# A change to a kernel

A Trainium2 kernel in raw Bass. Each change is traced through the code before it is run; then its result is given, and at the end why.

## The inputs

From the reference program:

~~~python
D_MODEL = 1024
BATCH = 1
SEQ = 1024
DEPTH = 2
DEC_BATCH = 8
DEC_SEQ = 1
PAST_LEN = 2048
PAGE_SIZE = 128
N_MIXERS = 2
N_ATTN_LAYERS = (DEPTH + 1) // 2
N_CONV_LAYERS = DEPTH // 2
N_HEADS = 16
HEAD_DIM = D_MODEL // N_HEADS
CONV_WIDTH = 3
D_FF = -(-8 * D_MODEL // (3 * 256)) * 256
Q_BLOCK = 128
RMS_EPS = 1e-6
FORGET_BIAS_INIT = 3.0
NEG_INF = -1e30
kernel_name = "fox_shortconv_hybrid_step"
_drawn_inputs = setup_inputs
def setup_inputs(seed: int = 0) -> dict:
    key = jax.random.key(seed)
    ks = jax.random.split(key, 24)
    n_pages = PAST_LEN // PAGE_SIZE
    n_used = DEC_BATCH * n_pages
    n_pool = n_used + (n_used + 3) // 4
    f32 = jnp.float32
    nrm = lambda k, shape, scale: jax.random.normal(k, shape, f32) * scale
    page_table = jax.random.permutation(ks[6], n_pool)[:n_used].reshape(DEC_BATCH, n_pages).astype(jnp.int32)
    return {
        "x_prompt": nrm(ks[0], (BATCH, SEQ, D_MODEL), 1.0),
        "x_sample": nrm(ks[1], (DEC_BATCH, DEC_SEQ, D_MODEL), 1.0),
        "cache_k": nrm(ks[2], (N_ATTN_LAYERS, n_pool, PAGE_SIZE, N_HEADS, HEAD_DIM), 1.0),
        "cache_v": nrm(ks[3], (N_ATTN_LAYERS, n_pool, PAGE_SIZE, N_HEADS, HEAD_DIM), 1.0),
        "cache_logf": jax.nn.log_sigmoid(FORGET_BIAS_INIT + nrm(ks[4], (N_ATTN_LAYERS, n_pool, PAGE_SIZE, N_HEADS), 1.0)),
        "state_conv": nrm(ks[5], (N_CONV_LAYERS, DEC_BATCH, CONV_WIDTH - 1, D_MODEL), 1.0),
        "page_table": page_table,
        "norm_mix": 1.0 + nrm(ks[7], (DEPTH, D_MODEL), 0.02),
        "norm_ffn": 1.0 + nrm(ks[8], (DEPTH, D_MODEL), 0.02),
        "w_ffn_in": nrm(ks[9], (DEPTH, D_MODEL, 2 * D_FF), D_MODEL ** -0.5),
        "w_ffn_out": nrm(ks[10], (DEPTH, D_FF, D_MODEL), D_FF ** -0.5),
        "norm_final": 1.0 + nrm(ks[11], (D_MODEL,), 0.02),
        "attn_w_qkvf": nrm(ks[12], (N_ATTN_LAYERS, D_MODEL, 3 * D_MODEL + N_HEADS), D_MODEL ** -0.5),
        "attn_b_f": FORGET_BIAS_INIT + nrm(ks[13], (N_ATTN_LAYERS, N_HEADS), 0.1),
        "attn_w_o": nrm(ks[14], (N_ATTN_LAYERS, D_MODEL, D_MODEL), D_MODEL ** -0.5),
        "conv_w_in": nrm(ks[15], (N_CONV_LAYERS, D_MODEL, 3 * D_MODEL), D_MODEL ** -0.5),
        "conv_kernel": nrm(ks[16], (N_CONV_LAYERS, CONV_WIDTH, D_MODEL), CONV_WIDTH ** -0.5),
        "conv_w_out": nrm(ks[17], (N_CONV_LAYERS, D_MODEL, D_MODEL), D_MODEL ** -0.5),
    }
def setup_inputs(seed=0):
    import zlib
    import numpy as np
    out = dict(_drawn_inputs(seed))
    spreads = {}
    factors = {}
    for name, (base, spread) in spreads.items():
        noise = np.random.default_rng([zlib.crc32(name.encode()), seed]).standard_normal(out[name].shape)
        drawn = base * np.exp(spread * noise) if base else spread * noise
        out[name] = __import__('jax').numpy.asarray(drawn.astype(out[name].dtype))
    for name, factor in factors.items():
        out[name] = (out[name] * factor).astype(out[name].dtype)
    return out
~~~

## The kernel

This version passes the check below. Parts that the changes do not touch are left out, as marked.

~~~python
from contextlib import ExitStack, contextmanager
import concourse.bass as bass
from concourse import mybir
F32 = mybir.dt.float32
F32R = mybir.dt.float32r
BF16 = mybir.dt.bfloat16
I32 = mybir.dt.int32
ALU = mybir.AluOpType
ACT = mybir.ActivationFunctionType
X_AXIS = mybir.AxisListType.X
P = 128
NEG_INF = -1e30
# ... lines 13 to 37 left out
):
    _, S, D = x_prompt.shape
    NSEQ = x_sample.shape[0]
    _, POOL, PAGE, H, DH = cache_k.shape
    NPG = page_table.shape[1]
    DFF = w_ffn_out.shape[1]
    T = S + NSEQ
    KT = D // P
    TT = S // P
    NB = 3
    TB = T // NB
    BANK = 512
    NPAIR = H // 2
    QS = DH ** -0.5
    NPAGES = NSEQ * NPG
    KSLOT, VSLOT = 3, 3
    HID = DFF // P
    CHUNKS = [6, 6, 5, 5]
    UNITS = [(7, 0), (7, 1), (6, 0), (6, 1), (5, 0), (5, 1), (4, 0), (4, 1), (3, 0), (2, 0), (1, 0), (0, 0)]
# ... lines 57 to 69 stand in the diff
    assert DH * 2 == P and NPG == 16 and NPAGES == P and sum(CHUNKS) == HID
    x_tok = x_prompt.rearrange("o (t p) d -> p (o t) d", p=P)
    x_smp = x_sample.rearrange("b o d -> (b o) d")
    k_pages = cache_k.rearrange("l g p h d -> (l g) p (h d)")
    v_pages = cache_v.rearrange("l g p h d -> (l g) p (h d)")
    logf_pages = cache_logf.rearrange("l g p h -> (l g) (p h)")
    w_qkvf = attn_w_qkvf.rearrange("l k n -> (l k) n")
    w_o = attn_w_o.rearrange("l k n -> (l k) n")
    w_cin = conv_w_in.rearrange("l k n -> (l k) n")
    w_cout = conv_w_out.rearrange("l k n -> (l k) n")
    w_in = [w_ffn_in[l, :, :] for l in range(2)]
# ... lines 81 to 89 left out
    with ctx:
# ... lines 91 to 112 left out
        ones = sb("ones", [P, P], F32)
# ... lines 114 to 117 left out
        s_bias = sb("s_bias", [P, H, NPAGES], F32, att)
# ... lines 119 to 129 left out
        pages_sb = sb("pages_sb", [1, NPAGES], I32, att)
        with ExitStack() as front:
# ... lines 132 to 141 left out
            lf = sb("lf", [P, PAGE * H], F32, front)
            lc = sb("lc", [P, PAGE * H], F32, front)
# ... lines 144 to 156 left out
            tot = sb("tot", [P, H], F32, front)
            mask_f = sb("mask_f", [P, P], F32, front)
        with ExitStack() as loop:
            vpage = sb("vpage", [P, VSLOT, D], F32, loop)
            kpage = sb("kpage", [P, KSLOT, D], F32, loop)
            q_bc = sb("q_bc", [P, D], F32, loop)
            s_raw = sb("s_raw", [P, NPG, H], F32, loop)
# ... lines 164 to 183 left out
            z = sb("z", [P, NPG + 1, H], F32, loop)
            ps = sb("ps", [P, NPG + 1, H], F32, loop)
# ... lines 186 to 219 left out
        lf_in = sem("lf_in")
# ... lines 221 to 251 left out
        lgt = sem("lgt")
        ncd = sem("ncd")
        q4d = [sem(f"q4d{r}") for r in range(3)]
# ... lines 255 to 261 left out
        lct = sem("lct")
# ... lines 263 to 297 left out
        kin = [sem(f"kin{n}") for n in range(KSLOT)]
        vin = [sem(f"vin{n}") for n in range(VSLOT)]
# ... lines 300 to 349 left out
        def phase(i, n):
            return (NSLOT * i + n - BASE) // PACE, (NSLOT * i + n - BASE) % PACE
# ... lines 352 to 355 left out
        def _(sp):
# ... lines 357 to 379 left out
            def load_q(n):
                if n > 0:
                    sp.wait_ge(w_lod[w_slot(n - 1)], w_count(n - 1))
                sp.dma_start(raw[0][:, :, :], w_tile(w_qkvf, 0, KT, n % 3 * D + n // 3 * P)).then_inc(w_raw[0], 16)
            def load_p(m):
                if m >= VSLOT:
                    sp.wait_ge(vfr, m - VSLOT + 1)
                sp.dma_start(vpage[:, m % VSLOT, :], w_qkvf[m % KT * P:(m % KT + 1) * P, m // KT * D:(m // KT + 1) * D])\
                  .then_inc(vin[m % VSLOT], 16)
            def page_id(n):
                return sp.value_load(pages_sb[0:1, bass.ds(n, 1)], min_val=0, max_val=POOL - 1)
            def load_k(n):
                if n >= KSLOT:
                    sp.wait_ge(kfr, n - KSLOT + 1)
                src = k_pages[bass.ds(page_id(n), 1), :, :].rearrange("a p n -> p (a n)")
                sp.dma_start(kpage[:, n % KSLOT, :], src).then_inc(kin[n % KSLOT], 16)
            def load_v(n):
                m = NPROJ + n
                sp.wait_ge(vfr, m - VSLOT + 1)
                src = v_pages[bass.ds(page_id(n), 1), :, :].rearrange("a p n -> p (a n)")
                sp.dma_start(vpage[:, m % VSLOT, :], src).then_inc(vin[m % VSLOT], 16)
            def load_query(b):
                if b > 0:
                    sp.wait_ge(kml, NPG * b)
                sp.dma_start(q_bc[:, :], q_spill[b:b + 1, :].to_broadcast([P, D])).then_inc(qbi, 16)
            load_q(0)
            sp.wait_ge(rsm, 1)
            sp.wait_ge(hst, 1)
            load_p(0)
            sp.wait_ge(vec_t, 1)
            load_p(1)
            load_p(2)
            for m in range(VSLOT, KT):
                load_p(m)
# ... lines 414 to 419 stand in the diff
            for g in range(KSLOT):
                load_k(g)
            sp.wait_ge(q4d[0], 1)
            for j in range(4):
                sp.dma_start(q_spill[:, 256 * j:256 * (j + 1)], qkv4[0][32 * j:32 * j + NSEQ, :]).then_inc(qsp, 16)
# ... lines 425 to 441 stand in the diff
                    sp.dma_start(dst[:, 256 * j:256 * (j + 1)], qkv4[r][32 * j:32 * j + NSEQ, :]).then_inc(out0, 16)
            def pair(i):
                for n in range(NSLOT):
                    if n == 1 and i < LAST:
                        load_q(3 * i + 5)
                    if n == 5 and i < LAST - 1:
                        load_q(3 * i + 6)
                    if n == 10 and i < LAST - 1:
                        load_q(3 * i + 7)
                    if i == LAST and n == 0:
                        wl[0].value = w_count(3 * NPAIR - 1) - 1
# ... lines 453 to 460 left out
                    if r == PACE - 1 and 1 <= b + 2 < NSEQ:
                        load_query(b + 2)
                    for g in range(NPAGES - KSLOT):
                        if KEY_AT[g] == slot:
                            load_k(g + KSLOT)
                    for m in range(NPROJ + NPAGES - VSLOT):
                        if VAL_AT[m] == slot:
                            if m + VSLOT < NPROJ:
                                load_p(m + VSLOT)
                            else:
                                load_v(m + VSLOT - NPROJ)
# ... lines 472 to 493 left out
            def ffn_loads(l):
                h0 = 0
                for n in CHUNKS:
                    with counted_loop(sp, 0, n, {wl[0]: 1, wl[1]: 1}) as j:
                        load_w(0, w_tile(w_in[l], 0, KT, j * P + h0 * P))
                        load_w(1, w_tile(w_in[l], 0, KT, j * P + (h0 * P + DFF)))
                    out_loads(w_out[l], h0 * P, n)
                    h0 += n
# ... lines 502 to 517 left out
        def _(gp):
# ... lines 519 to 521 left out
            def then(ins):
                ins.then_inc(po, 1)
                gp.wait_ge(po, steps.up())
            gp.memset(xs4[:, :], 0.0).then_inc(x_z, 1)
            gp.memset(eps[:, :], RMS_EPS)
            then(gp.memset(ones[:, :], 1.0))
            gp.affine_select(out=ident[:, :], in_=ones[:, :], compare_op=ALU.is_equal, fill=0.0, base=0,
                             pattern=[[-1, P]], channel_multiplier=1).then_inc(cst, 1)
            then(gp.memset(mask_f[:, :], 0.0))
            gp.affine_select(out=mask_f[:, :], in_=mask_f[:, :], compare_op=ALU.is_ge, fill=NEG_INF, base=0,
                             pattern=[[-1, P]], channel_multiplier=1).then_inc(cst, 1)
            then(gp.affine_select(out=suffix[:, :], in_=ones[:, :], compare_op=ALU.is_ge, fill=0.0, base=0,
                                  pattern=[[-1, P]], channel_multiplier=1))
            then(gp.affine_select(out=suffix[:, :], in_=suffix[:, :], compare_op=ALU.is_ge, fill=0.0, base=NPG - 1,
                                  pattern=[[NPG, NSEQ], [0, NPG]], channel_multiplier=-1))
            then(gp.affine_select(out=owner[:, :], in_=ones[0:NSEQ, :], compare_op=ALU.is_ge, fill=0.0, base=0,
                                  pattern=[[1, P]], channel_multiplier=-NPG))
            gp.affine_select(out=owner[:, :], in_=owner[:, :], compare_op=ALU.is_ge, fill=0.0, base=NPG - 1,
                             pattern=[[-1, P]], channel_multiplier=NPG).then_inc(cst, 1)
            then(gp.memset(sel_id[:, :], 0.0))
            for q in range(4):
                ins = gp.affine_select(out=sel_id[:, :], in_=sel_id[:, :], compare_op=ALU.not_equal, fill=1.0,
                                       base=-32 * q, pattern=[[-1, H]], channel_multiplier=1)
                if q < 3:
                    then(ins)
# ... lines 547 to 555 left out
            gp.tensor_scalar(negd[:, :], sel_id[:, 0:NSEQ], -1.0, -NEG_INF, ALU.add, ALU.mult).then_inc(mfd, 1)
            then(gp.memset(w_lo[0][:, :, :].bitcast(F32), 0.0))
# ... lines 558 to 560 left out
            gp.indirect_dma_start(out=lf[:, :], out_offset=None, in_=logf_pages,
                                  in_offset=bass.IndirectOffsetOnAxis(ap=page_col[:, 0:1], axis=0)).then_inc(lf_in, 16)
# ... lines 563 to 569 left out
            def add_squares(total, tile, first=False):
# ... lines 571 to 573 left out
                gp.tensor_tensor(total, total, tile, ALU.add).then_inc(sqa, 1)
# ... lines 575 to 582 left out
            def multiply(n):
                gp.wait_ge(kin[n % KSLOT], 16 * (n // KSLOT + 1))
                if n % NPG == 0:
                    gp.wait_ge(qbi, 16 * (n // NPG + 1))
                gp.tensor_tensor(kpage[:, n % KSLOT, :], kpage[:, n % KSLOT, :], q_bc[:, :], ALU.mult).then_inc(kml, 1)
# ... lines 588 to 590 left out
            def v_rows(i):
                gp.wait_ge(tkl, 2 * i + 2)
                gp.wait_ge(ktd, 16 * (i + 1))
                gp.tensor_tensor(tok[:, :, :].rearrange("p t (h d) -> p t h d", d=DH),
                                 v_pack[:, :, :, 0, :].bitcast(F32), v_pack[:, :, :, 1, :].bitcast(F32),
                                 ALU.add).then_inc(vtk, 1)
# ... lines 597 to 600 left out
            def sample_scores(b):
                gp.wait_ge(kfr, NPG * (b + 1))
                if b > 0:
                    gp.wait_ge(sa6, b)
                bias = s_bias[:, :, b * NPG:(b + 1) * NPG].rearrange("p h g -> p g h")
                gp.tensor_tensor(z[:, 0:NPG, :], s_raw[:, :, :], bias, ALU.add).then_inc(zad, 1)
            def multiply_for(slot):
                for n in range(NPAGES):
                    if KEY_AT[n] == slot:
                        multiply(n)
            multiply(0)
            low_q(2)
            multiply(1)
            low_query(0)
            multiply(2)
# ... lines 616 to 621 stand in the diff
                    slot = NSLOT * i + n
                    b, r = phase(i, n)
                    if n == 3:
                        v_rows(i)
                    if n == 1 and i < LAST:
                        low_q(3 * i + 4)
                    if n == 5 and i < LAST:
                        low_q(3 * i + 5)
                    if n == 10 and i < LAST - 1:
                        low_q(3 * i + 6)
                    if n == 13 and i < LAST:
                        low_keys(i + 1)
# ... lines 634 to 644 stand in the diff
                        gp.tensor_tensor(stile[:, :, :], stile[:, :, :],
                                         negd[:, :].unsqueeze(2).to_broadcast([P, NSEQ, H // 4]), ALU.add).then_inc(sn3, 1)
                    multiply_for(slot + 1)
            for i in range(NPAIR):
                pair(i)
            wh[0].value, wh[1].value = w_count(3 * NPAIR - 1), w_count(3 * NPAIR - 2)
            sq.value = sums.value = KT
            low(0)
            low(1)
            z3 = t2[:, 0:T]
            rsc = Count(rs)
            def out_lows(last=False, final=False):
# ... lines 657 to 662 left out
                if final:
                    gp.wait_ge(rs, rsc.up())
                    then(gp.memset(z3, 0.0))
# ... lines 666 to 698 left out
        def _(act):
# ... lines 700 to 703 left out
            def then(ins):
                ins.then_inc(ac, 1)
                act.wait_ge(ac, steps.up())
# ... lines 707 to 713 left out
            then(act.activation(junk[:, :], xs4[:, :], ACT.Square, accum_out=rstd4[:, 0:1]))
# ... lines 715 to 770 left out
            then(act.activation(et[:, :], zt[:, :], ACT.Abs))
# ... lines 772 to 819 left out
            def select(i):
                for h in range(2):
                    r = slice(h * DH, (h + 1) * DH)
                    ins = act.activation(sel[h][r, :], ones[r, :], ACT.Copy, scale=sel_id[r, 2 * i + h:2 * i + h + 1])
# ... lines 824 to 827 left out
            def sample_row(b):
                if b == 0:
                    act.wait_ge(sn4, 1)
                act.activation(z[:, NPG:NPG + 1, :], s_new[:, b:b + 1, :], ACT.Copy).then_inc(zrow, 1)
# ... lines 832 to 871 left out
            act.wait_ge(lgt, 2)
# ... lines 873 to 877 left out
            def sample_new():
                act.wait_ge(sn3, 1)
                for j in range(4):
                    r = slice(32 * j, 32 * (j + 1))
                    ins = act.activation(s_new[r, :, HQ * j:HQ * (j + 1)], stile[r, :, :], ACT.Copy)
                ins.then_inc(sn4, 1)
            def pair(i):
# ... lines 885 to 906 left out
                if i > 0:
                    store_output(i - 1, 0)
                sample(1)
                exponentials(i, 2)
                normalise(i, 7)
                sample(2)
                if not more:
                    high(0)
                exponentials(i, 3)
                total(i, 6)
                sample(3)
# ... lines 918 to 923 stand in the diff
                high_turned(i, 0)
                total(i, 5)
                store_values(i)
                sample(5)
                exponentials(i, 6)
                high_turned(i, 1)
                normalise(i, 5)
                sample(6)
                exponentials(i, 7)
                high_turned(i, 2)
                total(i, 4)
                sample(7)
                exponentials(i, 8)
                high_turned(i, 3)
                normalise(i, 4)
                sample(8)
                exponentials(i, 9)
                output_halves(i, 3)
# ... lines 942 to 949 stand in the diff
                    high(1)
                exponentials(i, 10)
                store_output(i, 3)
                high_turned(i, 5)
                normalise(i, 2)
                sample(10)
                exponentials(i, 11)
                high_turned(i, 6)
                normalise(i, 1)
                sample(11)
                if more:
# ... lines 961 to 1066 left out
        def _(pe):
# ... lines 1068 to 1104 left out
                for t in range(TT):
                    ins = pe.transpose(PS[:, base + t * P:base + (t + 1) * P], xtok[:, t, k * P:(k + 1) * P], ident[:, :])
                ins.then_inc(ftr, 1)
            def gate_step(k):
                pe.wait_ge(alo, k + 1)
                for n, (w, x) in enumerate(((w_hi[0], a_hi), (w_hi[0], a_lo), (w_lo[0], a_hi))):
                    for b in range(2):
                        ins = pe.matmul(bank(6 + b), w[:, k, :], x[:, k, b * BANK:(b + 1) * BANK],
                                        start=k == 0 and n == 0, stop=k == KT - 1 and n == 2)
                if k == KT - 1:
                    ins.then_inc(mm[0], 1)
# ... lines 1116 to 1128 stand in the diff
                                    vpage[:, m % VSLOT, 256 * j:256 * (j + 1)], start=k == 0, stop=k == KT - 1)
                ins.then_inc(vfr, 1)
            turn_x(0)
            turn_x(1)
            pe.wait_ge(wf_in, 16)
            pe.wait_ge(hsd, 1)
            for k in range(KT):
                ins = pe.matmul(PS[0:NSEQ, 0:H], hs[:, k, :], wf[:, k, :], start=k == 0, stop=k == KT - 1)
            pe.wait_ge(vec_d, 1)
# ... lines 1138 to 1146 stand in the diff
                proj_page(m)
            wlo[0].up()
            sq = Count(sqa)
            def sum_squares(total):
                for _ in range(KT):
                    sq.up()
                pe.wait_ge(sqa, sq.value)
                pe.matmul(bank(6), ones[:, :], total[:, 0:BANK], start=True, stop=True)
                pe.matmul(bank(7), ones[:, :], total[:, BANK:S], start=True, stop=True)
                pe.matmul(PS[:, RS_TAIL:RS_TAIL + NSEQ], ones[:, :], total[:, S:T], start=True, stop=True)\
                  .then_inc(rs, 1)
# ... lines 1158 to 1162 left out
            def sample_max(b):
# ... lines 1164 to 1166 left out
                else:
                    pe.wait_ge(q4d[2], 1)
                pe.transpose(PS[0:H, 7 * BANK + S_MAX:7 * BANK + S_MAX + P], zmax[:, :], ident[:, :]).then_inc(sa2, 1)
            def sample_spread(b):
                pe.wait_ge(sa3, b + 1)
                pe.matmul(bank(7, S_SPREAD, S_SPREAD + H), ones[0:H, :], mdiag[:, :], start=True, stop=True)\
                  .then_inc(sa4, 1)
            def sample_sum(b):
                pe.wait_ge(sa7, b + 1)
                for j in range(4):
                    ins = pe.matmul(quadrant(j, S_SUM, S_SUM + 1), psum_s[:, HQ * j:HQ * (j + 1)], ones[:, 0:1],
                                    start=True, stop=True)
                ins.then_inc(sa8, 1)
            def value_page(b, g):
                n = NPROJ + b * NPG + g
                if g == 0:
                    pe.wait_ge(sa6, b + 1)
                pe.wait_ge(vin[n % VSLOT], 16 * (n // VSLOT + 1))
                page_product(g, vpage[:, n % VSLOT, :])
# ... lines 1186 to 1190 left out
            def value_new():
                for j in range(4):
                    pe.matmul(quadrant(j, S_OUT, S_OUT + 256), ps[:, NPG, HQ * j:HQ * (j + 1)],
                              qkv4[2][:, :], start=False, stop=True)
            def sample_turn(b):
                pe.wait_ge(so1, b + 1)
                for c in range(2):
                    ins = pe.transpose(bank(7, S_OUT + c * P, S_OUT + (c + 1) * P), o_rows[:, c * P:(c + 1) * P],
                                       ident[:, :])
                ins.then_inc(so2, 1)
# ... lines 1201 to 1276 left out
            def pair(i):
# ... lines 1278 to 1283 left out
                for n in range(NSLOT):
# ... lines 1285 to 1301 left out
                            fill(1)
                        rest -= 3
                    b, r = phase(i, n)
                    if r == 0 and b > 0:
                        sample_turn(b - 1)
                    if r == 3 and b >= 0:
                        sample_spread(b)
                    if n > TURN:
                        values(i, n - TURN - 1)
                    if n >= TURN:
                        turn_block(i, n - TURN)
# ... lines 1313 to 1319 stand in the diff
                            else:
                                value_page((m - NPROJ) // NPG, (m - NPROJ) % NPG)
                    if r == PACE - 1 and b >= 0:
                        value_new()
                        sample_sum(b)
            def project(n, a, k0=0, k1=KT):
                for k in range(k0, k1):
                    projection(n, a, k)
            def turn_pages(g):
                if g == 0:
                    pe.wait_ge(lcb, 1)
# ... lines 1331 to 1333 left out
                for h in range(4 * g, 4 * g + 4):
                    ins = pe.transpose(bank(4 + g % 2, h % 4 * P, (h % 4 + 1) * P),
                                       lf[:, :].rearrange("p (r h) -> p r h", h=H)[:, :, h], ident[:, :])
                ins.then_inc(lbt, 1)
            project(0, 0, 0, 4)
            pe.wait_ge(gzc, 1)
            for t in range(TT):
                ins = pe.transpose(bank(0, P + t * H, P + (t + 1) * H), gz[:, t * P:(t + 1) * P], ident[0:H, 0:H])
            ins.then_inc(ztt, 1)
            project(0, 0, 4, 8)
            pe.wait_ge(dgd, 1)
            for n in range(2):
                ins = pe.matmul(bank(4 + n), ones[:, :], diag[:, 4 * n:4 * n + 4, :].rearrange("p t c -> p (t c)"),
# ... lines 1347 to 1357 stand in the diff
              .then_inc(lco, 1)
            project(1, 1)
            turn_pages(0)
            turn_pages(1)
            project(2, 0)
# ... lines 1363 to 1368 stand in the diff
            wlo[0].value, wlo[1].value = w_count(3 * NPAIR - 1), w_count(3 * NPAIR - 2)
            bl = Count(blo)
            def out_product(kts, fresh=False):
                open_product(0, fresh)
                product_steps(0, b_hi, b_lo, range(kts - 1), kts, bl)
                open_product(1, fresh)
                product_steps(1, b_hi, b_lo, range(2), kts)
                product_steps(0, b_hi, b_lo, [kts - 1], kts, bl)
                product_steps(1, b_hi, b_lo, range(2, kts), kts)
                with counted_loop(pe, 1, KT // 2, {wlo[0]: 1, wlo[1]: 1, evd[0]: 1, evd[1]: 1}) as i:
                    product(0, b_hi, b_lo, kts)
                    product(1, b_hi, b_lo, kts)
            def next_norm():
# ... lines 1382 to 1389 left out
            def final_product(kts):
# ... lines 1391 to 1415 left out
                for t in range(TT):
                    pe.matmul(bank(3, t, t + 1), t2[:, t * P:(t + 1) * P], ones[:, 0:1], start=True, stop=True)
                pe.matmul(PS[0:NSEQ, 3 * BANK + TT:3 * BANK + TT + 1], t2[:, S:T], ones[:, 0:1], start=True, stop=True)\
# ... lines 1419 to 1450 left out
        def _(dve):
            steps = Count(dv)
            def then(ins):
                ins.then_inc(dv, 1)
                dve.wait_ge(dv, steps.up())
            done = [Count(mm[s]) for s in range(2)]
            ah, rqc, rrc = ctr(ahi, rq, rr)
            def low_normed(m, x, norm):
# ... lines 1459 to 1465 left out
                dve.scalar_tensor_tensor(out=out, in0=x, scalar=g, in1=hi.bitcast(F32), op0=ALU.mult,
# ... lines 1467 to 1472 left out
            def read_out(s, out, scale=1.0):
                dve.wait_ge(mm[s], done[s].up())
                return dve.scalar_tensor_tensor(out=blocks(out), in0=group(s), scalar=scale, in1=blocks(rinv[:, :]),
                                                op0=ALU.mult, op1=ALU.mult)
# ... lines 1477 to 1480 left out
            dve.tensor_copy(ident_b[:, :], ident[:, :])
            dve.tensor_copy(mask_b[:, :], mask_f[:, :])
            dve.memset(bank(1), 1.0).then_inc(b7d, 1)
            dve.wait_ge(hst, 1)
            dve.tensor_copy(xsr[:, :, :].rearrange("p k b -> p (k b)"),
                            PS[:, 7 * BANK:7 * BANK + KT * NSEQ]).then_inc(xsd, 1)
            dve.wait_ge(rsm, 1)
            dve.reciprocal(rstd4[:, 0:1], rstd4[:, 1:2]).then_inc(rs4, 1)
            dve.wait_ge(vec_d, 1)
            dve.wait_ge(xsd, 1)
# ... lines 1491 to 1496 stand in the diff
                    if m >= 3:
                        dve.wait_ge(xsp[m % 3], 16 * (m // 3))
                        dve.wait_ge(alo, m - 2)
                    base = (2 + 2 * (m % 2)) * BANK
                    dve.tensor_copy(xf[m % 3][:, :], PS[:, base:base + S]).then_inc(fev, 1)
                if m > 0:
                    dve.wait_ge(fev, m)
                    dve.wait_ge(ahi, ah.up())
# ... lines 1505 to 1518 stand in the diff
            dve.wait_ge(r8d, 1)
            dve.tensor_tensor(zt[:, 0:TT * H].rearrange("p (t h) -> p t h", h=H),
                              bank(0, P, P + TT * H).rearrange("p (t h) -> p t h", h=H),
                              rstd8[:, :].unsqueeze(2).to_broadcast([P, TT, H]), ALU.mult)
            then(dve.tensor_scalar(zt[0:NSEQ, TT * H:(TT + 1) * H], bank(0, 0, H)[0:NSEQ], rstd4[0:NSEQ, 0:1], None, ALU.mult))
            z3v = zt[:, :].rearrange("p (t h) -> p t h", h=H)
            dve.tensor_tensor(z3v, z3v, bf_bc[:, :].unsqueeze(1).to_broadcast([P, TT + 1, H]), ALU.add).then_inc(zzd, 1)
            dve.wait_ge(rs, 1)
            dve.tensor_copy(rinv[:, 0:S], PS[:, 4 * BANK:6 * BANK]).then_inc(rvd, 1)
            dve.wait_ge(fa, 1)
            dve.tensor_scalar(wt[:, :], et[:, :], 1.0, None, ALU.add).then_inc(wtd, 1)
            def evacuate(n, a):
# ... lines 1531 to 1544 left out
                dve.scalar_tensor_tensor(out=dst[:, x], in0=bank(2 + a), scalar=QS if r == 0 else 1.0, in1=rinv[:, x],
                                         op0=ALU.mult, op1=ALU.mult).then_inc(eva, 1)
            def key_page(n):
                dve.wait_ge(kml, n + 1)
                dve.tensor_reduce(s_raw[:, n % NPG, :], kpage[:, n % KSLOT, :].rearrange("p (h d) -> p h d", d=DH),
                                  X_AXIS, ALU.add).then_inc(kfr, 1)
# ... lines 1551 to 1558 left out
            def sample_shift(b):
                dve.wait_ge(sa4, b + 1)
                dve.tensor_tensor(z[:, :, :], z[:, :, :], bank(7, S_SPREAD, S_SPREAD + H).unsqueeze(1).to_broadcast([P, NPG + 1, H]),
                                  ALU.subtract).then_inc(sa5, 1)
            def sample_sums(b):
                dve.wait_ge(sa6, b + 1)
                dve.tensor_reduce(psum_s[:, :], ps[:, :, :].rearrange("p g h -> p h g"), X_AXIS, ALU.add).then_inc(sa7, 1)
            def sample_scale(b):
                dve.wait_ge(sa8, b + 1)
                then(dve.reciprocal(rl[:, :], bank(7, S_SUM, S_SUM + 1)))
                dve.tensor_scalar(o_rows[:, :], bank(7, S_OUT, S_OUT + 256), rl[:, 0:1], None, ALU.mult).then_inc(so1, 1)
            def sample_output(b):
                dve.wait_ge(so2, b + 1)
                for c in range(2):
                    for e in range(2):
                        r = slice(e * DH, (e + 1) * DH)
                        src = bank(7, S_OUT + c * P, S_OUT + (c + 1) * P).rearrange("p (j n) -> p j n", n=32)
                        dst = o_smp[:, :, b:b + 1].rearrange("p (j c) b -> p j (c b)", c=2)
                        ins = dve.tensor_copy(dst[r, :, c:c + 1], src[r, :, 2 * c + e:2 * c + e + 1])
                ins.then_inc(sa9, 1)
            def maxima(i, n):
# ... lines 1580 to 1586 left out
                if c == 1:
                    then(ins)
# ... lines 1589 to 1600 left out
            def output_sums(i, jj):
# ... lines 1602 to 1605 left out
                for h in range(2):
                    r = slice(h * DH, (h + 1) * DH)
                    dve.tensor_tensor(o_part[j % 2][r, :], bank(6, 256 * h, 256 * (h + 1))[r], o_tmp[r, :], ALU.add)\
# ... lines 1609 to 1620 left out
            dve.wait_ge(fa, 2)
            then(dve.tensor_scalar(wt[:, :], wt[:, :], 1.0, None, ALU.subtract))
            then(dve.tensor_scalar(mt[:, :], wt[:, :], 0.0, None, ALU.is_equal))
            then(dve.tensor_tensor(wt[:, :], wt[:, :], mt[:, :], ALU.add))
            then(dve.reciprocal(wt[:, :], wt[:, :]))
            then(dve.tensor_tensor(wt[:, :], wt[:, :], et[:, :], ALU.mult))
            then(dve.tensor_tensor(wt[:, :], wt[:, :], nt[:, :], ALU.mult))
            then(dve.tensor_tensor(et[:, :], et[:, :], mt[:, :], ALU.mult))
            then(dve.tensor_tensor(wt[:, :], wt[:, :], et[:, :], ALU.add))
            dve.scalar_tensor_tensor(out=lt[:, :], in0=zt[:, :], scalar=0.0, in1=wt[:, :], op0=ALU.min, op1=ALU.subtract)\
               .then_inc(ltd, 1)
# ... lines 1632 to 1650 stand in the diff
            then(dve.tensor_copy(tot[:, :], bank(0, 32, 32 + H)))
            dve.tensor_tensor(lf[:, :].rearrange("p (r h) -> p r h", h=H),
                              tot[:, :].unsqueeze(1).to_broadcast([P, PAGE, H]),
                              lc[:, :].rearrange("p (r h) -> p r h", h=H), ALU.subtract).then_inc(lcb, 1)
            evacuate(1, 1)
            key_page(1)
            for n in range(2):
                dve.wait_ge(lbt, n + 1)
                dve.tensor_copy(s_bias[:, 4 * n:4 * n + 4, :].rearrange("p h g -> p (h g)"), bank(4 + n % 2)).then_inc(lbe, 1)
            key_page(2)
            evacuate(2, 0)
            for n in range(2, 4):
                dve.wait_ge(lbt, n + 1)
# ... lines 1664 to 1669 stand in the diff
                    b, r = phase(i, n)
                    if r == 0 and b > 0:
                        sample_output(b - 1)
                    if 0 <= b < NSEQ:
                        if r == 1:
                            sample_tops(b)
                        if r == 2:
                            sample_maxima(b)
                        if r == 3:
                            sample_shift(b)
                        if r == 4:
                            sample_sums(b)
# ... lines 1682 to 1694 stand in the diff
                    if r == PACE - 1 and b >= 0:
                        sample_scale(b)
                maxima(i, 0)
                keys(0)
                if i > 0:
                    output_sums(i - 1, 0)
                low_values(i)
                scale(0)
                maxima(i, 1)
                keys(1)
                scale(1)
# ... lines 1706 to 1762 left out
                scale(12)
                keys(13)
                low_turned(i, 8)
                scale(13)
                keys(14)
                output_sums(i, 1)
                low_turned(i, 9)
                scale(14)
                if more:
                    evacuate(3 * i + 5, 0)
                if more:
                    evacuate(3 * i + 5, 1)
            for i in range(NPAIR):
                pair(i)
            output_sums(LAST, 0)
            evc = [Count(ev[s]) for s in range(2)]
            done[0].value, done[1].value = w_count(3 * NPAIR - 1), w_count(3 * NPAIR - 2)
            bh = Count(bhi)
            dve.wait_ge(sa9, NSEQ)
            for m in range(KT + 1):
                if m < KT:
                    if m >= 4:
                        dve.wait_ge(blo, m - 3)
                    dve.wait_ge(oin[m % 4], 16 * (m // 4 + 1))
                    dve.tensor_copy((t0, t1, t2, t3)[m % 4][:, S:T], o_smp[:, m, :]).then_inc(oas, 1)
                if m > 0:
                    dve.wait_ge(oas, m)
                    dve.wait_ge(bhi, bh.up())
# ... lines 1791 to 1798 left out
            def final_adds():
                g = NORMS["final"]
                for m in range(KT):
                    s = m % 2
                    dve.wait_ge(mm[s], done[s].up())
                    dve.tensor_tensor(blocks(x_res[:, m, :]), group(s), blocks(x_res[:, m, :]), ALU.add).then_inc(ev[s], 1)
# ... lines 1805 to 1807 left out
                    dve.tensor_scalar((t0, t1)[m % 2][:, :], x_res[:, m, :], vecs[:, m, g:g + 1], None, ALU.mult)\
                       .then_inc(yt, 1)
                dve.tensor_tensor(smp_g[:, :, :], x_res[:, :, S:T], vecs[:, :, g:g + 1].to_broadcast([P, KT, NSEQ]),
                                  ALU.mult).then_inc(ysm, 1)
# ... lines 1812 to 1816 left out
                for t in range(0, TT, 2):
                    dve.tensor_scalar(y_tok[:, t, :], y_tok[:, t, :], r_col[:, t:t + 1], None, ALU.mult).then_inc(yrv, 1)
                dve.tensor_scalar(y_smp[:, :], PS[0:NSEQ, 0:D], r_col[0:NSEQ, TT:TT + 1], None, ALU.mult).then_inc(yrv, 1)
            def out_adds(norm=None):
# ... lines 1821 to 1823 left out
                with counted_loop(dve, 0, KT // 2, per) as i:
                    for s in range(2):
                        x = tile(x_res, 2 * i + s)
                        dve.wait_ge(mm[s], done[s].up())
                        dve.tensor_tensor(blocks(x), group(s), blocks(x), ALU.add).then_inc(ev[s], 1)
# ... lines 1829 to 1835 left out
            def ffn(norm):
                for c, n in enumerate(CHUNKS):
                    with counted_loop(dve, 0, n, {done[0]: 1, done[1]: 1, evc[0]: 1, evc[1]: 1, sl: 1, prc: 1,
# ... lines 1839 to 1845 left out
                        dve.tensor_tensor(t1[:, :], t1[:, :], t0[:, :], ALU.mult).then_inc(prd, 1)
# ... lines 1847 to 1854 left out
            then(dve.memset(t2[:, 0:2], 0.0))
            bh.value = bh.value + HID
            with counted_loop(dve, 0, KT // 2, {done[0]: 3, done[1]: 3, evc[0]: 3, evc[1]: 3, prc: 2, bh: 2, bl: 2,
                                                steps: 2 * 6}) as i:
                for m in range(2):
# ... lines 1860 to 1870 left out
                    then(dve.tensor_tensor(t2[:, 2:T + 2], t2[:, 2:T + 2], t1[:, :], ALU.mult))
                    dve.tensor_copy(conv_rows[:, bass.ds(f, 1), :].rearrange("p a r -> p (a r)"), t2[:, S:T + 2])\
                       .then_inc(cvt, 1)
                    then(dve.tensor_scalar(t3[:, :], t2[:, 2:T + 2], vec(TAP + 2), None, ALU.mult))
                    then(dve.scalar_tensor_tensor(out=t3[:, 0:S], in0=t2[:, 1:S + 1], scalar=vec(TAP + 1),
                                                  in1=t3[:, 0:S], op0=ALU.mult, op1=ALU.add))
                    then(dve.scalar_tensor_tensor(out=t3[:, 0:S], in0=t2[:, 0:S], scalar=vec(TAP),
                                                  in1=t3[:, 0:S], op0=ALU.mult, op1=ALU.add))
                    for j in (1, 0):
                        prev = vec(PREV, 24).rearrange("p (b j) -> p b j", j=2)[:, :, j]
                        then(dve.scalar_tensor_tensor(out=t3[:, S:T], in0=prev, scalar=vec(TAP + j),
                                                      in1=t3[:, S:T], op0=ALU.mult, op1=ALU.add))
                    dve.tensor_tensor(t3[:, :], t3[:, :], t0[:, :], ALU.mult).then_inc(prd, 1)
# ... lines 1884 to 1892 left out
def kernel(**inputs):
# ... lines 1894 to 1905 left out
    lc, _, w1, _ = inputs["state_conv"].shape
    outs = [(b, s, d), (db, ds, d), (la, b, s, h, dh), (la, b, s, h, dh), (la, b, s, h),
            (la, db, ds, h, dh), (la, db, ds, h, dh), (la, db, ds, h), (lc, b, w1, d), (lc, db, w1, d)]
# ... lines 1909 to 1913 left out
~~~

## The check

Each version is built for the chip and then run in the instruction-level simulator with its race detector on. The run must end, and the outputs must be finite and agree with the reference within bounds. A version can fail by a data race, a semaphore race, a deadlock, NaN or inf, wrong values, a read of memory that it has not written, or a refusal by the build. The simulator fills memory that was never written with NaN and refuses most reads of bytes that still belong to an earlier tile. The race detector takes semaphore waits and drains, with what follows from them, as order. Queue order serves between TensorE's matmuls and transposes, except in the row-tile case below; on another engine it does not order a compute instruction's write after an earlier compute instruction's read, whatever the distance. It also counts as data races, when nothing orders them, two engines on one PSUM bank and 32-partition quadrant, reads included; two matmuls from different row tiles of one tiling mode into one bank and quadrant; and two Pool instructions in which different Q7 cores both read or both write the same 16 partitions, the cores being counted from each operand's start partition. A wait on an engine's compute instruction covers its earlier compute instructions. Most reads of SBUF or PSUM bytes last written under another tensor's name are refused, padding included.

## Change 1, to the kernel above

~~~diff
--- before.py
+++ after.py
@@ -57,13 +57,14 @@
     BLOCKS = [(3, 0), (3, 1), (3, 2), (3, 3), (2, 0), (2, 1), (2, 2), (1, 0), (1, 1), (0, 0)]
     NSLOT, NUNIT, NBLK, TURN = 15, 12, 10, 5
     FILL = [4, 5, 5, 5, 5, 2, 2, 2, 2, 2, 2, 2, 3, 3, 4]
-    BASE, PACE = 14, 13
-    KEYS = [1, 2, 2, 3, 4, 5, 5, 6, 7, 8, 8, 9, 10, 11, 11, 12]
-    VALS = [4, 5, 5, 6, 6, 7, 7, 8, 8, 9, 9, 10, 10, 11, 11, 12]
-    FRONT_KEYS = 4
-    KEY_AT = [-1] * FRONT_KEYS + list(range(NPG - FRONT_KEYS)) + [BASE + PACE * (b - 1) + g for b in range(1, NSEQ) for g in KEYS]
+    BASE, PACE = 8, 14
+    KEYS = [2, 2, 3, 4, 4, 5, 6, 6, 7, 8, 8, 9, 10, 10, 11, 12]
+    VALS = [4, 5, 5, 6, 7, 7, 8, 8, 9, 9, 10, 11, 11, 12, 12, 13]
+    FRONT_KEYS = 6
+    KEY_AT = [-1] * FRONT_KEYS + [0, 0, 1, 2, 2, 3, 4, 4, 5, 6]
+    KEY_AT += [BASE + PACE * (b - 1) + g for b in range(1, NSEQ) for g in KEYS]
     NPROJ = 3 * KT
-    VAL_AT = [-1] * KT + [0, 0, 1, 2, 2, 3, 4, 4] + [6, 7, 7, 8, 9, 9, 10, 10]
+    VAL_AT = [-1] * (2 * KT) + [0, 1, 2, 3, 4, 5, 6, 7]
     VAL_AT += [BASE + PACE * b + g for b in range(NSEQ) for g in VALS]
     LAST_OF = {3: 3, 2: 6, 1: 8, 0: 9}
     assert TB * NB == T and TB <= BANK and PAGE == P and NPAIR == NSEQ == KT == TT == 8
@@ -414,6 +415,8 @@
             sp.wait_ge(xsd, 1)
             sp.dma_start(x_spill.rearrange("k p t -> p k t")[:, :, S:T], xsr[:, :, :]).then_inc(xss, 16)
             load_q(1)
+            for m in range(KT, KT + VSLOT):
+                load_p(m)
             sp.wait_ge(misc_in, 48)
             sp.wait_ge(ftr, KT)
             sp.wait_ge(sqr, 8)
@@ -425,17 +428,21 @@
             sp.wait_ge(qsp, 64)
             load_query(0)
             load_q(2)
+            for m in range(KT + VSLOT, KT + VSLOT + 4):
+                load_p(m)
+            load_k(3)
+            load_q(3)
+            for m in range(KT + VSLOT + 4, 2 * KT + VSLOT):
+                load_p(m)
+            for g in range(KSLOT + 1, KSLOT + 3):
+                load_k(g)
             sp.wait_ge(ltd, 1)
             sp.dma_start(logf_prompt.rearrange("l o (t p) h -> p (l o t) h", p=P),
                          lt[:, 0:TT * H].rearrange("p (t h) -> p t h", h=H)).then_inc(out0, 16)
             sp.dma_start(logf_sample.rearrange("l b o h -> (l b o) h"), lt[0:NSEQ, TT * H:(TT + 1) * H]).then_inc(out0, 16)
-            for m in range(KT, KT + VSLOT):
-                load_p(m)
-            load_k(3)
-            load_q(3)
-            for g in range(KSLOT + 1, KSLOT + FRONT_KEYS):
+            load_q(4)
+            for g in range(KSLOT + 3, KSLOT + FRONT_KEYS):
                 load_k(g)
-            load_q(4)
             def store_sample(r, dst):
                 sp.wait_ge(q4d[r], 1)
                 for j in range(4):
@@ -616,6 +623,8 @@
             multiply(3)
             low_keys(0)
             low_q(3)
+            multiply(4)
+            multiply(5)
             multiply_for(0)
             def pair(i):
                 for n in range(NSLOT):
@@ -634,11 +643,11 @@
                         low_query(i + 1)
                     if r == 0 and 0 <= b < NSEQ:
                         sample_scores(b)
-                    if i == 0 and n == 6:
+                    if i == 0 and n == 1:
                         gp.wait_ge(q4d[0], 1)
                         gp.wait_ge(q4d[1], 1)
                         gp.tensor_tensor(o_rows[:, :], qkv4[0][:, :], qkv4[1][:, :], ALU.mult).then_inc(sn1, 1)
-                    if i == 0 and n == 8:
+                    if i == 0 and n == 3:
                         gp.wait_ge(sn2, 1)
                         then(gp.tensor_tensor(stile[:, :, :], snew4[:, :].unsqueeze(1).to_broadcast([P, NSEQ, H // 4]),
                                               sel_id[:, 0:NSEQ].unsqueeze(2).to_broadcast([P, NSEQ, H // 4]), ALU.mult))
@@ -918,6 +927,8 @@
                 exponentials(i, 4)
                 normalise(i, 6)
                 sample(4)
+                if i == 0:
+                    sample_new()
                 if more:
                     high_q(3 * i + 5)
                 exponentials(i, 5)
@@ -942,8 +953,6 @@
                 high_turned(i, 4)
                 normalise(i, 3)
                 sample(9)
-                if i == 0:
-                    sample_new()
                 if i < LAST - 1:
                     high_q(3 * i + 6)
                 if not more:
@@ -1116,13 +1125,13 @@
             def quadrant(j, a, b, n=7):
                 return PS[32 * j:32 * j + HQ, n * BANK + a:n * BANK + b]
             def proj_page(m):
-                n, k = (1 if m < KT else 7), m % KT
+                n, k = (1 if m < 2 * KT else 7), m % KT
                 if m == 0:
                     pe.wait_ge(hsd, 1)
                 if m == KT:
+                    pe.wait_ge(q4d[0], 1)
+                if m == 2 * KT:
                     pe.wait_ge(b7d, 2)
-                if m == 2 * KT:
-                    pe.wait_ge(q4d[1], 1)
                 pe.wait_ge(vin[m % VSLOT], 16 * (m // VSLOT + 1))
                 for j in range(4):
                     ins = pe.matmul(PS[32 * j:32 * j + NSEQ, n * BANK:n * BANK + 256], hs[:, k, :],
@@ -1138,9 +1147,9 @@
             pe.wait_ge(w_lod[0], 1)
             pe.wait_ge(b7d, 1)
             for k in range(KT):
-                gate_step(k)
                 if k + 2 < KT:
                     turn_x(k + 2)
+                gate_step(k)
                 if k >= 3:
                     proj_page(k - 3)
             for m in range(5, KT):
@@ -1313,7 +1322,7 @@
                     fill(rest)
                     if r == 1 and 0 <= b < NSEQ:
                         sample_max(b)
-                    for m in range(KT, NPROJ + NPAGES):
+                    for m in range(2 * KT, NPROJ + NPAGES):
                         if VAL_AT[m] == NSLOT * i + n:
                             if m < NPROJ:
                                 proj_page(m)
@@ -1347,11 +1356,15 @@
                                 start=True, stop=True)
             ins.then_inc(rs, 1)
             project(0, 1)
+            for m in range(KT, KT + 4):
+                proj_page(m)
             pe.wait_ge(ltd, 1)
             for t in range(TT):
                 ins = pe.transpose(PS[0:H, 6 * BANK + t * P:6 * BANK + (t + 1) * P], lt[:, t * H:(t + 1) * H], ident[:, :])
             ins.then_inc(lgt, 1)
             project(1, 0)
+            for m in range(KT + 4, 2 * KT):
+                proj_page(m)
             pe.wait_ge(lct, 1)
             pe.matmul(bank(0, 32, 32 + H), suffix[:, :], tot[:, :], start=True, stop=False)
             pe.matmul(bank(0, 32, 32 + H), owner[:, :], lt[0:NSEQ, TT * H:(TT + 1) * H], start=False, stop=True)\
@@ -1363,6 +1376,7 @@
             turn_pages(2)
             turn_pages(3)
             project(2, 1)
+            pe.wait_ge(q4d[1], 1)
             for i in range(NPAIR):
                 pair(i)
             values(LAST, NBLK - 1)
@@ -1491,6 +1505,13 @@
             dve.tensor_tensor(hs[:, :, :], xsr[:, :, :],
                               vecs[:, :, NORMS["mix0"]:NORMS["mix0"] + 1].to_broadcast([P, KT, NSEQ]), ALU.mult).then_inc(hsd, 1)
             g = NORMS["mix0"]
+            lf3 = lf[:, :].rearrange("p (r h) -> p h r", h=H)
+            lc3 = lc[:, :].rearrange("p (r h) -> p h r", h=H)
+            def gate_sums(h0, h1):
+                dve.wait_ge(lf_in, 16)
+                for h in range(h0, h1):
+                    ins = dve.tensor_tensor_scan(lc3[:, h, :], ones[:, 0:PAGE], lf3[:, h, :], 0.0, ALU.mult, ALU.add)
+                return ins
             for m in range(KT + 1):
                 if m < KT:
                     dve.wait_ge(ftr, m + 1)
@@ -1505,14 +1526,18 @@
                     dve.scalar_tensor_tensor(out=a_lo[:, m - 1, 0:S], in0=xf[(m - 1) % 3][:, :], scalar=vecs[:, m - 1, g:g + 1],
                                              in1=a_hi[:, m - 1, 0:S].bitcast(F32), op0=ALU.mult, op1=ALU.subtract)\
                        .then_inc(alo, 1)
+                if 5 <= m < KT:
+                    gate_sums(2 * m - 10, 2 * m - 8)
             def project_sample(r):
                 dve.wait_ge(vfr, KT * (r + 1))
                 dve.wait_ge(rs4, 1)
-                n = 1 if r == 0 else 7
+                n = 1 if r < 2 else 7
                 dve.tensor_scalar(qkv4[r][:, :], bank(n, 0, 256), rstd4[:, 0:1], QS if r == 0 else 1.0, ALU.mult, ALU.mult)\
                    .then_inc(q4d[r], 1)
             dve.wait_ge(ssd, 1)
             dve.reciprocal(rstd8[:, :], rstd8[:, :]).then_inc(r8d, 1)
+            then(gate_sums(6, H))
+            dve.tensor_copy(tot[:, :], lc[:, (PAGE - 1) * H:PAGE * H]).then_inc(lct, 1)
             project_sample(0)
             dve.wait_ge(ztt, 1)
             dve.wait_ge(misc_in, 48)
@@ -1632,19 +1657,14 @@
             evacuate(0, 1)
             dve.wait_ge(lgt, 1)
             dve.tensor_tensor_scan(cum[:, :], gone[:, :], PS[0:H, 6 * BANK:8 * BANK], 0.0, ALU.mult, ALU.add).then_inc(lgt, 1)
-            dve.wait_ge(lf_in, 16)
-            lf3 = lf[:, :].rearrange("p (r h) -> p h r", h=H)
-            lc3 = lc[:, :].rearrange("p (r h) -> p h r", h=H)
-            for h in range(H):
-                ins = dve.tensor_tensor_scan(lc3[:, h, :], ones[:, 0:PAGE], lf3[:, h, :], 0.0, ALU.mult, ALU.add)
-            then(ins)
-            dve.tensor_copy(tot[:, :], lc[:, (PAGE - 1) * H:PAGE * H]).then_inc(lct, 1)
+            dve.wait_ge(lgt, 2)
             dve.memset(bank(7), 1.0).then_inc(b7d, 1)
             dve.wait_ge(ncd, 2)
             for q in range(2):
                 dve.scalar_tensor_tensor(out=negcum[32 + 64 * q:32 + 64 * q + H, :], in0=cum[:, :], scalar=-1.0,
                                          in1=negcum[0:H, :].bitcast(F32), op0=ALU.mult, op1=ALU.subtract).then_inc(ncd, 1)
             evacuate(1, 0)
+            project_sample(1)
             key_page(0)
             dve.wait_ge(lco, 1)
             dve.wait_ge(lct, 1)
@@ -1664,6 +1684,8 @@
                 dve.tensor_copy(s_bias[:, 4 * n:4 * n + 4, :].rearrange("p h g -> p (h g)"), bank(4 + n % 2)).then_inc(lbe, 1)
             key_page(3)
             evacuate(2, 1)
+            key_page(4)
+            key_page(5)
             def pair(i):
                 more = i < LAST
                 def keys(n):
@@ -1682,13 +1704,11 @@
                     for g in range(NPAGES):
                         if KEY_AT[g] == NSLOT * i + n:
                             key_page(g)
-                    if i == 0 and n == 5:
-                        project_sample(1)
-                    if i == 0 and n == 7:
+                    if i == 0 and n == 2:
                         dve.wait_ge(sn1, 1)
                         dve.tensor_reduce(snew4[:, :], o_rows[:, :].rearrange("p (h d) -> p h d", d=DH), X_AXIS, ALU.add)\
                            .then_inc(sn2, 1)
-                    if i == 0 and n == 12:
+                    if i == 0 and n == 9:
                         project_sample(2)
                 def scale(n):
                     b, r = phase(i, n)
~~~

### Trace

1. Hunks in the diff's order.
 - Constants: `BASE, PACE = 8, 14`, new `KEYS`, `VALS`, `FRONT_KEYS = 6`, `KEY_AT`, `VAL_AT`; these are slot indices for `kpage` and `vpage` work.
 - SP: `load_p(8..10)` after `load_q(1)`; then after `load_q(2)`: `load_p(11..14)`, `load_k(3)`, `load_q(3)`, `load_p(15..18)`, `load_k(4..5)`; then, after `ltd`, `load_q(4)` and `load_k(6..8)`. Semaphores `vfr`, `kfr`, `vin`, `kin`.
 - Pool: `multiply(4)`, `multiply(5)` before the pairs; the `sn1` product moves from slot 6 to 1 and the `stile` block from 8 to 3.
 - ACT: `sample_new()` moves from after `sample(9)` to after `sample(4)`.
 - PE: `proj_page` uses bank 1 for m < 16 and has new waits; `turn_x(k + 2)` goes before `gate_step(k)`; the slot loop starts at 16; `proj_page(8..11)` and `proj_page(12..15)` move to the front; a wait on `q4d[1]` precedes the pairs.
 - DVE: `gate_sums` is split over the x loop; the `tot` copy is earlier; `dve.wait_ge(lgt, 2)` is added; `project_sample(1)` sits before `key_page(0)`; `key_page(4)`, `key_page(5)` precede the pairs; `snew4` and `project_sample(2)` move to slots 2 and 9.

2. Key tables. `KEY_AT` holds 6 entries of -1, ten front entries, then 7·16 = 112: 128 in all. SP's front loads are 0..2, 3, 4..5 and `range(6, 9)`, so 0..8. `KEY_AT[6] = 0` then issues `load_k(9)`. The counts join without a gap.

3. Value tables. `VAL_AT` holds 16 of -1, 8 entries, then 128: 152 = 24 + 128. Front loads are 0..7, 8..10, 11..14 and 15..18. `VAL_AT[16] = 0` gives `load_p(19)`. Every page is loaded exactly once; the order remains to be tested.

4. `gate_sums` coverage. m = 5 gives heads 0..1, m = 6 gives 2..3, m = 7 gives 4..5, and `gate_sums(6, H)` gives 6..15. Each call waits `lf_in` at 16, so `lf` has landed. The `tot` copy follows `then(gate_sums(6, H))`, whose `dv` wait covers the earlier scans as well. The later rewrite of `tot` comes behind `dve.wait_ge(lco, 1)`, raised after PE's `suffix` matmul on `tot`. This closes.

5. Is the reordering of `turn_x` and `gate_step` circular? `gate_step(k)` needs `alo` at k + 1, made in DVE trip m = k + 1, which needs `ftr` at k + 2. That comes from `turn_x(k + 1)`, issued in PE trip k - 1. `turn_x(k + 2)` now comes even sooner; its own opening waits are left out. DVE's tile copies alternate between banks 2-3 and 4-5, while the gate uses 6-7. No cycle is visible in the printed lines.

6. Bank 1 reuse. `proj_page(8)` opens a new group with `start=k == 0` after `pe.wait_ge(q4d[0], 1)`. `q4d[0]` is the increment on DVE's read of bank 1, so the overwrite is ordered. Bank 7's `memset` now waits `lgt` at 2, which is raised by the scan that reads banks 6 and 7, so that order is also explicit.

7. The front value pages against SP order. PE runs `project(0, 1)` and then `proj_page(8..11)`.
 - Pages 8, 9, 10 are loaded after `vfr` 6, 7, 8, available once the front `proj_page(5..7)` complete.
 - `load_p(11)` waits `vfr` 9, raised by `proj_page(8)`. `load_p(12)` waits 10, `load_p(13)` waits 11, `load_p(14)` waits 12.
 - `proj_page(11)` raises `vfr` to 12 and needs only pages up to 11. These four loads can all be issued.

 After `load_p(14)` SP comes to `load_k(3)`.

8. Can `load_k(3)` proceed? With n = 3 and `KSLOT` = 3, `if n >= KSLOT: sp.wait_ge(kfr, n - KSLOT + 1)` waits for `kfr` at 1. The printed increment of `kfr` is in `key_page`: `X_AXIS, ALU.add).then_inc(kfr, 1)`. So the first DVE `key_page(0)` has to complete.

9. What stands in front of `key_page(0)` on DVE? The new text is `evacuate(1, 0)`, `project_sample(1)`, `key_page(0)`. `project_sample(1)` starts with `dve.wait_ge(vfr, KT * (r + 1))`, with r = 1: `vfr` at 16. DVE's stream is in order, so `key_page(0)` cannot pass this wait.

10. Can `vfr` come to 16 while SP stands at `load_k(3)`? Each `proj_page` adds one; value pages come only in later slots. So `proj_page(15)` must run. It does `pe.wait_ge(vin[m % VSLOT], 16 * (m // VSLOT + 1))`: slot 15 % 3 = 0, count 16·6 = 96. Slot 0 is filled by pages 0, 3, 6, 9, 12 and 15, at 16 each.
 - Without page 15, `vin[0]` stops at 80.
 - Pages 12, 13 and 14 are loaded, so at best `proj_page(12..14)` bring `vfr` to 15.

 Page 15 is the first trip of `for m in range(KT + VSLOT + 4, 2 * KT + VSLOT)`, with 8 + 3 + 4 = 15, and that loop stands after `load_k(3)` and `load_q(3)` on SP.

11. Does some other path break the circle? `load_p` and `load_v` are the printed writers of `vin`, both on SP, and `load_v` is reached only in later slots. `kfr` has no other printed increment. PE cannot skip the `vin` wait and DVE cannot reach `key_page(0)` without `vfr` 16. The circle is SP `kfr` 1 → DVE `project_sample(1)` `vfr` 16 → PE `proj_page(15)` `vin[0]` 96 → SP `load_p(15)`. In the old order `project_sample(1)` stood at slot 5, after `key_page(0)`, so the same `load_k(3)` wait was free. Each engine having its own stream and meeting the others only through semaphores, as the Trainium skill's architecture page says, nothing else can release it.

12. Remaining places, briefly. Pool's `multiply(4)` and `multiply(5)` need pages behind `kfr` 2 and 3, met by `key_page(1)` and `key_page(2)` if the front were passed. Pool's slot-1 product waits `q4d[1]`, raised before the pairs. Project 2 at slot 9 follows the last `VAL_AT` front entry at slot 7. `sn3` comes from Pool slot 3 and ACT consumes it after `sample(4)`. None of these is reached.

13. Could a race be reported before the stall? The accesses moved ahead of it are the scans, the `tot` copy, bank 1's second group and the earlier page loads; steps 4, 6 and 7 give them waits. `vpage` slots are reloaded only behind `vfr`. The turn order's own wait is unseen, a small doubt.

14. Weighing: the circle in steps 8 to 11 holds on every schedule, with `kfr` at 0, `vfr` at 15 and `vin[0]` at 80. No earlier fault shows in the printed lines. The forecast is a deadlock in the front section, before the first pair.

Verdict before the run: it deadlocks (chance of passing: 3 in 100).

### Result

The version deadlocked.

~~~text
DeadlockException: Deadlock detected!
simulate(): machine quiescent with 52 timeline(s) still parked — deadlock:
  core 0 I-161: parked on SemWait { wait: SyncWait { sync_type: semaphore, id: 213, ant_name: Some("kfr"), wait_mode: sem_ge_imm, wait_value: Some(1), wait_reg: None }, receive_overhead_ns: 0 }
  core 0 I-18597: parked on SemWait { wait: SyncWait { sync_type: semaphore, id: 214, ant_name: Some("vfr"), wait_mode: sem_ge_imm, wait_value: Some(16), wait_reg: None }, receive_overhead_ns: 11 }
  core 0 I-4652: parked on SemWait { wait: SyncWait { sync_type: semaphore, id: 205, ant_name: Some("kin0"), wait_mode: sem_ge_imm, wait_value: Some(32), wait_reg: None }, receive_overhead_ns: 35 }
  core 0 I-5631: parked on SemWait { wait: SyncWait { sync_type: semaphore, id: 174, ant_name: Some("eva"), wait_mode: sem_ge_imm, wait_value: Some(4), wait_reg: None }, receive_overhead_ns: 8 }
[cut]
~~~

## Trying a fix

Step 11 found this circle: the message's `kfr` 1 is SP's `load_k(3)`, `vfr` 16 is DVE's `project_sample(1)`, `kin0` 32 is Pool's `multiply(3)`. `key_page(0)` must go first. Also, 8 + 14*8 = 120 lies past slot 119, so `sample_turn(7)` and `sample_output(7)` never run.

~~~diff
--- before.py
+++ after.py
@@ -1381,4 +1381,5 @@
                 pair(i)
             values(LAST, NBLK - 1)
+            sample_turn(NSEQ - 1)
             wlo[0].value, wlo[1].value = w_count(3 * NPAIR - 1), w_count(3 * NPAIR - 2)
             bl = Count(blo)
@@ -1665,6 +1666,6 @@
                                          in1=negcum[0:H, :].bitcast(F32), op0=ALU.mult, op1=ALU.subtract).then_inc(ncd, 1)
             evacuate(1, 0)
+            key_page(0)
             project_sample(1)
-            key_page(0)
             dve.wait_ge(lco, 1)
             dve.wait_ge(lct, 1)
@@ -1796,4 +1797,5 @@
                 pair(i)
             output_sums(LAST, 0)
+            sample_output(NSEQ - 1)
             evc = [Count(ev[s]) for s in range(2)]
             done[0].value, done[1].value = w_count(3 * NPAIR - 1), w_count(3 * NPAIR - 2)
~~~

`key_page(0)` raises `kfr`, SP reaches `load_p(15)`, and `vfr` comes to 16. Pool already stands at `multiply(3)`, so `low_q(2)` is done and `load_q(3)` likely passes. The two calls after the pairs bring `sa9` to 8, which DVE awaits before the output product. Risk remains in left-out schedule lines tied to the old phases, in reused memory, and in waits of `sample_max`. A pass is more likely than not. Chance of passing: 72 in 100.

The patched version passed the check.

The run confirms that the three edits together remove the deadlock and bring no fault that the check sees; it tested none alone, so the `sa9` stop is recounted, not shown, and the patched version was not run on a chip. The swap cures the circle and keeps the change's moves; it gives up only having `project_sample(1)` ahead of `key_page(0)`. The forecast's worries over left-out lines did not come true.

## Why change 1 failed

The rule comes from the code's own waits: an in-order queue must not wait for work whose input is loaded behind a wait that only its own later instruction can free. Before the change, `key_page(0)` preceded `project_sample(1)`, and phase 8 began at slot 14 + 13·8 = 118, inside the range. A closing step tied to a phase start needs a slot there or a call after the loop.

A chip would hang as well: the Trainium skill's page on hangs names unsatisfiable semaphore waits as a cause.

The trace in hindsight. The forecast was right, and by the real cause: steps 8 to 11 decide the case and hold, and the values 80, 96 and 15 recount correctly.

Step 12 missed a second deadlock: `sa9` would end at 7 under `dve.wait_ge(sa9, NSEQ)`. No run showed this alone, since the patched version already adds both closing calls.

Steps 5 and 13 rested partly on left-out waits; the pass of the patched version leaves no simulator fault there.

To carry over. When loads and their consumers are reordered across engines, list for each blocking wait which instruction on each other queue must finish first, and look for a needed load queued behind it. When phase constants change, compute whether the last phase's closing step still falls inside the slot range.
